# A change to a kernel

A Trainium2 kernel in raw Bass. Each change is traced through the code before it is run; then its result is given, and at the end why.

## The inputs

From the reference program:

~~~python
D_MODEL = 1024
BATCH = 1
SEQ = 256
DEPTH = 1
NSA_HEADS = 8
NSA_KV_GROUPS = 2
NSA_HPG = NSA_HEADS // NSA_KV_GROUPS
NSA_HEAD_DIM = 64
CMP_BLOCK = 32
CMP_STRIDE = 16
CMP_HIDDEN = 256
SLC_BLOCK = 64
SLC_TOPK = 16
WINDOW = 512
Q_BLOCK = 128
GDN_HEADS = 4
GDN_HEAD_DIM = 128
GDN_CONV = 4
GDN_CHUNK = 64
N_EXPERTS = 32
TOP_K = 4
D_EXPERT = 1024
SWIGLU_LIMIT = 7.0
SWIGLU_ALPHA = 1.702
MOE_ROW_BLOCK = 256
EPS = 1e-6
NEG = -1e30
NSA_WIDTH = NSA_HEADS * NSA_HEAD_DIM
NSA_KV_WIDTH = NSA_KV_GROUPS * NSA_HEAD_DIM
GDN_WIDTH = GDN_HEADS * GDN_HEAD_DIM
MIX_WIDTH = NSA_WIDTH + GDN_WIDTH
IN_SPLITS = (NSA_WIDTH, NSA_KV_WIDTH, NSA_KV_WIDTH, NSA_KV_WIDTH, NSA_KV_WIDTH, NSA_KV_WIDTH,
             NSA_KV_WIDTH, 3 * NSA_HEADS, 3 * GDN_WIDTH, GDN_WIDTH, GDN_HEADS, GDN_HEADS)
IN_WIDTH = sum(IN_SPLITS)
kernel_name = 'hybrid_nsa_gdn_moe_block'
~~~

The reference program's inputs, by name, type and shape:

~~~text
x: float32 [1, 256, 1024]
attn_norm_g: float32 [1, 1024]
w_in: float32 [1, 1024, 3360]
nsa_q_norm_g: float32 [1, 64]
nsa_kc_norm_g: float32 [1, 64]
nsa_ks_norm_g: float32 [1, 64]
nsa_kw_norm_g: float32 [1, 64]
cmp_k_pos: float32 [1, 32, 64]
cmp_k_w1: float32 [1, 2048, 256]
cmp_k_b1: float32 [1, 256]
cmp_k_w2: float32 [1, 256, 64]
cmp_k_b2: float32 [1, 64]
cmp_v_pos: float32 [1, 32, 64]
cmp_v_w1: float32 [1, 2048, 256]
cmp_v_b1: float32 [1, 256]
cmp_v_w2: float32 [1, 256, 64]
cmp_v_b2: float32 [1, 64]
nsa_out_norm_g: float32 [1, 512]
gdn_conv_w: float32 [1, 4, 1536]
gdn_a_log: float32 [1, 4]
gdn_dt_bias: float32 [1, 4]
gdn_out_norm_g: float32 [1, 128]
w_out: float32 [1, 1024, 1024]
ffn_norm_g: float32 [1, 1024]
router_w: float32 [1, 1024, 32]
router_b: float32 [1, 32]
exp_w_gate: float32 [1, 32, 1024, 1024]
exp_b_gate: float32 [1, 32, 1024]
exp_w_up: float32 [1, 32, 1024, 1024]
exp_b_up: float32 [1, 32, 1024]
exp_w_down: float32 [1, 32, 1024, 1024]
exp_b_down: float32 [1, 32, 1024]
~~~

## The kernel

This version passes the check below. Parts that the changes do not touch are left out, as marked.

~~~python
from contextlib import ExitStack
import concourse.bass as bass
from concourse import mybir
F32 = mybir.dt.float32
I32 = mybir.dt.int32
ACT = mybir.ActivationFunctionType
ALU = mybir.AluOpType
AX = mybir.AxisListType
P = 128
SEQ = 256
D = 1024
T2 = SEQ // P
KC = D // P
# ... lines 14 to 17 left out
NE = 32
# ... lines 19 to 22 left out
PAIRS = NE // 2
BODY = 5
LAPS = 6
TURNS = (PAIRS - 1) // BODY
CHUNKS = 12
# ... lines 28 to 30 left out
C_ID = 0
C_IO = C_ID + P
C_ONE = C_IO + CAP
# ... lines 34 to 41 left out
C_END = C_CX + 2 * 16
# ... lines 43 to 51 left out
B_AL = B_RB + NE
B_DT = B_AL + 4
B_END = B_DT + 4
B_B1 = 0
B_B2 = B_B1 + 256
B_CEND = B_B2 + 2 * DH
SLABS = ["c", "b", "a", "q1", "q0", "q2", "z", "w1k", "w1v", "wo_nsa", "wo_gdn"]
PIECES = {"c": 2, "wo_nsa": 2}
QKV = [2, 3, 0, 1, 4, 5]
# ... lines 61 to 67 stand in the diff
def slab_plan():
    uses, landed, plan = [0] * SLOTS, [0] * SLOTS, {}
    for i, name in enumerate(SLABS):
        s = i % FRONT_SLOTS
        landed[s] += 16 * PIECES.get(name, 1)
        plan[name] = (s, landed[s], uses[s])
        uses[s] += 1
# ... lines 75 to 81 left out
def pe_front_order():
# ... lines 83 to 85 left out
    for i, (t, b, g) in enumerate(attn_steps()):
        if i == 3:
            j += [("nat", 0, 1), ("nat", 1, 1), ("qT", 1), ("kT", 1)]
        elif i == 5:
            j += [("xT", 0, 1), ("xT", 1, 1), ("kk", 0), ("kk", 1), ("nat", 0, 0), ("nat", 1, 0)]
        elif i == 6:
            j += [("cmpT",)]
        elif i == 7:
# ... lines 94 to 104 left out
    for lv in range(1, LEVELS):
        for t in range(T2):
            j += [("P", lv, t), ("UT", lv - 1, t)] if lv > 1 else []
        j += fill[lv]
        for t in range(T2):
            j += [("TP" if lv < LEVELS - 1 else "PU", lv, t)]
        if lv == 4:
# ... lines 112 to 124 stand in the diff
        plan[job] = (b, used[b])
        used[b] += 1
    return plan
def hybrid_block(nc, a, out):
    slab, front_uses, front_landed = slab_plan()
    bank = bank_plan()
    fulls, seen = {}, [0] * 8
    for job in pe_front_order():
        if job not in LAST_USER:
            seen[bank[job][0]] += 1
            fulls[job] = seen[bank[job][0]]
    ctx = ExitStack()
    with ctx:
        def sb(name, cols, dt=F32):
            return ctx.enter_context(nc.sbuf_tensor(name, [P, cols], dt))
        sems = {}
        def sem(name):
            if name not in sems:
                sems[name] = ctx.enter_context(nc.semaphore(name))
            return sems[name]
# ... lines 145 to 148 left out
        nsa = sb("nsa", 8192 + 2048)
        rB = nsa[:, 8192:]
        late = {8: nsa[:, 6144:]}
        tables = sb("tables", C_ONE + 4096)
        late[9] = tables[:, C_ONE:]
        cst = tables[:, 0:C_END]
        bc = tables[:, C_END:C_END + B_END]
        rw = tables[:, C_END + B_END:C_END + B_END + KC * NE]
        vnew_ = tables[:, C_ONE + 3072:]
        assert C_END + B_END + KC * NE <= C_ONE + 3072
# ... lines 159 to 174 left out
        gain = nsa[:, 3904:4928]
        ident = cst[:, C_ID:C_ID + P]
        ones = cst[:, C_ONE:C_ONE + P]
        xt = x[:, :].rearrange("p (t d) -> p t d", t=T2)
        h = rA[:, :].rearrange("p (t d) -> p t d", t=T2)
        hT = rB[:, :].rearrange("p (c t) -> p c t", c=KC)
# ... lines 181 to 201 left out
        ub = nsa[:, 0:1024].rearrange("p (t n) -> p t n", t=T2)
        uc = nsa[:, 1024:1344].rearrange("p (t n) -> p t n", t=T2)
        nrm = nsa[:, 1344:2880].rearrange("p (t h d) -> p t h d", t=T2, h=12)
        z = nsa[:, 2880:3904].rearrange("p (t h d) -> p t h d", t=T2, h=4)
        qT = nsa[:, 3904:4928].rearrange("p (k t) -> p k t", k=4)
        kbd = nsa[:, 4928:6976].rearrange("p (b g q s) -> p b g q s", b=2, g=2, q=2)
        pcT = nsa[:, 6976:7488]
        vcb = nsa[:, 7488:7616]
        kcb = nsa[:, 7616:7680].rearrange("p (g q c) -> p g q c", g=2, q=2)
        pc = nsa[:, 7680:7936].rearrange("p (h g c) -> p h g c", h=4, g=2)
        smc = [nsa[:, 7936 + 128 * t:8064 + 128 * t].rearrange("p (h c) -> p h c", h=8) for t in range(T2)]
        pr = [attn[:, 1024 * i:1024 * i + 1024].rearrange("p (h s) -> p h s", h=4) for i in range(2)]
        def pT(t, g):
            if t == 0:
                v = attn[:, 2048 + 512 * g:2560 + 512 * g]
            else:
                v = (attn[:, 2048:3072], nsa[:, 1344:2368])[g]
# ... lines 219 to 228 left out
        def stat(n):
            pos_[0] += n
            assert pos_[0] <= 664
            return st[:, pos_[0] - n:pos_[0]]
        ssx, ssx2 = stat(T2), stat(T2)
        sc32 = stat(64).rearrange("p (t n) -> p t n", t=T2)
        gdt = stat(8).rearrange("p (t n) -> p t n", t=T2)
        gg = stat(8).rearrange("p (t n) -> p t n", t=T2)
        gcs = stat(8).rearrange("p (t n) -> p t n", t=T2)
        glast = stat(4)
        eal = stat(4)
        ssq = stat(16).rearrange("p (t n) -> p t n", t=T2)
        ssn = stat(24).rearrange("p (t n) -> p t n", t=T2)
        ssk = stat(1)
        sso = stat(8).rearrange("p (t n) -> p t n", t=T2)
        rsn = stat(T2)
        mx = [stat(4), stat(4)]
        den = [stat(4), stat(4)]
        mc, dc = stat(8), stat(8)
        lgp = stat(2 * (NE + 4)).rearrange("p (t n) -> p t n", t=T2)
        lg = lgp[:, :, 0:NE]
        rest = stat(2 * (NE + 4)).rearrange("p (t n) -> p t n", t=T2)
# ... lines 251 to 256 stand in the diff
        gsum = stat(2)
# ... lines 258 to 263 stand in the diff
        m_sg = nsa[:, 2048:2560]
        m_gs = m_g
        m_uc = nsa[:, 2560:3072]
        m_act = m_sg
        m_aT = nsa[:, 3072:3584]
        m_y = nsa[:, 3584:4608]
        m_selw = nsa[:, 4608:4864].rearrange("p (t n) -> p t n", t=T2)
        m_selwT = nsa[:, 4864:5120].rearrange("p (t n) -> p t n", t=T2)
        m_sel = [nsa[:, 5120 + 128 * i:5248 + 128 * i].rearrange("p (t n) -> p t n", t=T2) for i in range(2)]
        m_eb = [nsa[:, 5376 + 64 * i:5440 + 64 * i] for i in range(2)]
        m_gT = nsa[0:NE, 5504:5760].rearrange("p (t n) -> p t n", t=T2)
        ps = [ctx.enter_context(nc.psum_tensor(f"bank{b}", [P, 512], F32)) for b in range(8)]
        bG, bU, bA, bT1, bT2, bD, bS0, bS1 = ps
        scatter_bank = ((bS0, bT2), (bS1, bT1))
# ... lines 278 to 283 left out
        def signal_of(job):
            if job in LAST_USER:
                s, _, uses = slab[LAST_USER[job]]
                return freed[s], uses + 1
            b = bank[job][0]
            return bank_full[b], fulls[job]
        def full(eng, job):
            eng.wait_ge(*signal_of(job))
            return ps[bank[job][0]]
        def read(ins, job):
            ins.then_inc(bank_read[bank[job][0]], 1)
        def copied(eng, job):
            b, n = bank[job]
            eng.wait_ge(bank_read[b], n + 1)
        def chunk(r, turn, j):
            k = j % SLOTS
            s = EXPERT_RING[k]
            lap = r * ((6 * NE + SLOTS - 1 - k) // SLOTS) + turn * LAPS + j // SLOTS
            return s, lap + front_uses[s], lap * 16 + (front_landed[s] + 16)
        def used(eng, r, turn, j):
            s, uses, _ = chunk(r, turn, j)
# ... lines 305 to 320 left out
        def _(sp):
            cols = {"q0": 1304, "q1": 1816, "q2": 2328, "b": 512, "a": 0, "z": 2840}
            def load(name):
                s, _, uses = slab[name]
# ... lines 325 to 327 left out
                v = dst.rearrange("p (c n) -> p c n", c=KC)
                if name in cols:
                    sp.dma_start(v, wi[:, :, cols[name]:cols[name] + 512]).then_inc(landed[s], 16)
                elif name == "c":
                    sp.dma_start(v[:, :, 0:280], wi[:, :, 1024:1304]).then_inc(landed[s], 16)
                    sp.dma_start(v[:, :, 280:288], wi[:, :, 3352:3360]).then_inc(landed[s], 16)
                elif name in ("w1k", "w1v"):
# ... lines 335 to 337 left out
                elif name == "wo_gdn":
# ... lines 339 to 349 left out
            sp.dma_start(xt[:, 0, :], xi[0]).then_inc(sem("x0_landed"), 16)
            sp.dma_start(gain, a["attn_norm_g"][0].partition_broadcast(P)).then_inc(sem("gain_landed"), 16)
            sp.dma_start(xt[:, 1, :], xi[1]).then_inc(sem("x1_landed"), 16)
            sp.dma_start(cst[:, 0:C_ONE], a["const_table"][:, 0:C_ONE]).then_inc(sem("ident_landed"), 16)
# ... lines 354 to 357 left out
            sp.dma_start(cst[:, C_ONE:], a["const_table"][:, C_ONE:]).then_inc(sem("const_landed"), 16)
# ... lines 359 to 386 left out
            for i, nm in enumerate(("exp_b_down", "exp_b_gate", "exp_b_up")):
                sp.dma_start(btab[NE * i:NE * (i + 1), :], a[nm][0]).then_inc(sem("btab_landed"), 16)
            for name in SLABS[5:]:
                load(name)
            def chunks(r, turn, lo, hi):
                for j in range(lo, hi):
                    s, uses, _ = chunk(r, turn, j)
                    sp.wait_ge(freed[s], uses)
                    sp.dma_start(ringv(s), wexp[j % 6 // 2][turn * (2 * BODY) + j // 6, j % 2]).then_inc(landed[s], 16)
            def last_chunk():
                s, uses, _ = chunk(0, TURNS - 1, CHUNKS * (BODY + 1) - 1)
# ... lines 398 to 414 left out
            with sp.Fori(1, ROUNDS) as r:
                with sp.If(most > r * CAP):
# ... lines 417 to 421 left out
                    sp.dma_start(out[0].rearrange("(t p) d -> p t d", p=P), xt).then_inc(sem("out_written"), 16)
            sp.wait_ge(sem("out_written"), 4 * 16)
        @block.tensor
        def _(pe):
            order = iter(pe_front_order())
            def take(job):
                nxt = next(order)
                assert nxt == job, (nxt, job)
                b, n = bank[job]
                if n > 0:
                    pe.wait_ge(bank_read[b], n)
                return ps[b]
            def done(ins, job):
                ins.then_inc(signal_of(job)[0], 1)
# ... lines 436 to 443 left out
            def natural(job, t, name, n):
                s, val, _ = slab[name]
# ... lines 446 to 453 left out
            def qkv(i):
                s, val, _ = slab[f"q{i // 2}"]
# ... lines 456 to 524 left out
            def values(p):
                t, b, _ = steps[2 * p]
# ... lines 527 to 605 left out
            def cmp_output():
                copied(pe, ("hidT",))
                pe.wait_ge(sem("w2_landed"), 32)
                o = take(("cmp2",))
# ... lines 610 to 613 left out
                done(m, ("cmp2",))
            def cmp_keys_turned():
                pe.wait_ge(sem("kcn_ready"), 1)
                o = take(("kcT",))
                done(pe.transpose(o[0:64, 0:64], kcn[0:64, :], ident[0:64, 0:64]), ("kcT",))
            def cmp_scores(t):
                copied(pe, ("kcT",))
                o = take(("sc", t))
# ... lines 622 to 624 left out
                done(m, ("sc", t))
            def cmp_weights(t):
                pe.wait_ge(sem("pc_ready"), t + 1)
                o = take(("pcT", t))
                for k in range(4):
                    m = pe.transpose(o[0:64, k * P:(k + 1) * P], two_heads(pc[:, k, :, :]), ident)
                done(m, ("pcT", t))
            def cmp_values(t):
                copied(pe, ("pcT", t))
                pe.wait_ge(sem("vc_ready"), 1)
                done(pe.matmul(ps[6 + t][:, :], vcb[0:64, :], pcT[0:64, :], start=False, stop=True,
                               skip_group_check=True), ("OT", t))
            for lv in range(1, LEVELS):
# ... lines 638 to 643 left out
                elif lv == 3:
                    cmp_output()
                elif lv == 4:
                    cmp_keys_turned()
                elif lv == 6:
                    cmp_weights(0)
                for t in range(T2):
                    copied(pe, ("P", lv, t))
                    if lv > 1:
                        copied(pe, ("UT", lv - 1, t))
# ... lines 654 to 659 left out
                elif lv == 4:
                    cmp_scores(0)
                    cmp_scores(1)
            def token_norm(t):
                pe.wait_ge(sem("mixn_ready"), t + 1)
                copied(pe, ("OT", t))
                o = take(("ss", t))
                for k in range(4):
                    m = pe.matmul(o[:, 0:1], osq[:, t, k, :], ones[:, 0:1], start=(k == 0), stop=(k == 3))
                done(m, ("ss", t))
            def project(name, t, n):
                lo, sl = {"yg": (4, "wo_gdn"), "yn": (0, "wo_nsa")}[name]
                s, val, _ = slab[sl]
                w = ringv(s).rearrange("p (k n) -> p k n", k=4)
                pe.wait_ge(landed[s], val)
                if lo:
                    copied(pe, ("oT", t))
                else:
                    pe.wait_ge(sem("mixn_ready"), t + 1)
                o = take((name, t, n))
# ... lines 680 to 682 left out
                done(m, (name, t, n))
            def turn_gdn(t):
                pe.wait_ge(sem("og_ready"), t + 1)
                turn4(("oT", t), lambda hd: og[:, t, hd, :])
            def turn_x2(t, i):
                copied(pe, ("yg", t, i)), copied(pe, ("yn", t, i))
                turn4(("x2T", t, i), lambda c: xt[:, t, (4 * i + c) * P:(4 * i + c + 1) * P])
# ... lines 690 to 701 stand in the diff
            copied(pe, ("PU", LEVELS - 1, 1))
            pe.wait_ge(sem("kgd_ready"), 1)
            heads(("wT",), [kg], [invU[1]])
            cmp_values(0)
            cmp_weights(1)
            copied(pe, ("uv",))
            pe.wait_ge(sem("qg_ready"), 1)
# ... lines 709 to 711 left out
            copied(pe, ("s1",)), copied(pe, ("wT",)), copied(pe, ("nat", 1, 2))
# ... lines 713 to 718 left out
            copied(pe, ("v1",))
            heads(("o", 1), [qg, qkm4[:, 1]], [S1, vnew[:, 1]])
            project("yn", 1, 0)
            project("yn", 1, 1)
            project("yg", 0, 0)
            turn_gdn(1)
            project("yg", 0, 1)
            project("yg", 1, 0)
# ... lines 727 to 741 stand in the diff
                        rows = slice(NE * (w + 1), NE * (w + 2))
                        pe.matmul(o[64 * fh:64 * fh + 64, :], m_eb[buf][rows, :], btab[rows, 512 * fh:512 * fh + 512],
                                  start=True, stop=False, skip_group_check=True)
            banks_out(0, 1)
            pe.wait_ge(sem("btab_landed"), 48)
            pe.wait_ge(sem("eb_ready"), 1)
            biases(0)
            strict = cst[:, C_STR:C_STR + P]
            pe.wait_ge(sem("mask_ready"), 1)
            o = take(("pos",))
            pe.matmul(o[:, 0:NE], strict, chosen[:, 0, :], start=True, stop=True)
            pe.matmul(o[:, NE:3 * NE].rearrange("p (w n) -> p w n", w=2), ones,
                      bcast(chosen[:, 0:1, :], [P, 2, NE]), start=True, stop=False, skip_group_check=True)
            pe.wait_ge(sem("mask_ready"), T2)
# ... lines 756 to 761 stand in the diff
                pe.wait_ge(sem("sel_ready"), m + 1)
                if not first:
                    pe.wait_ge(sem("hg_read"), m)
                for t in range(T2):
                    for hf in range(2):
                        i = pe.matmul(bA[64 * hf:64 * hf + 64, :], m_sel[buf][:, t, :], h2[:, t, 512 * hf:512 * hf + 512],
                                      start=(t == 0), stop=(t == 1), skip_group_check=True)
                i.then_inc(sem("gathered"), 1)
            def turn_rows(m, first=False):
# ... lines 771 to 773 left out
                for j in range(4):
                    i = pe.transpose(bT1[:, j * P:(j + 1) * P], m_hg[:, j * P:(j + 1) * P], ident)
                i.then_inc(sem("rows_turned"), 1)
            def stream(o, r, turn, j0, lhs, opens=False, pieces=False):
                for j in (j0, j0 + 1):
                    s, _, val = chunk(r, turn, j)
# ... lines 780 to 783 left out
                    for c in range(4):
                        if apart and c < 3:
                            pe.wait_ge(sem(f"piece_landed{c}"), 16)
                        elif apart:
# ... lines 788 to 790 left out
                        for fh in range(2):
                            i = pe.matmul(o[64 * fh:64 * fh + 64, :], lt, w[:, c, 512 * fh:512 * fh + 512],
                                          start=(opens and cc == 0), stop=(cc == 7), skip_group_check=True)
# ... lines 794 to 796 left out
            def pair(r, turn, i, head=False, opens=False, last=False):
                it = r * PAIRS + turn * BODY + i
                j0 = CHUNKS * i
                for par in range(2):
# ... lines 801 to 809 left out
                    if par == 0:
                        pe.wait_ge(sem("selw_ready"), it + 1)
                        for t in range(T2):
                            i = pe.transpose(bS0[:, t * P:(t + 1) * P], m_selw[:, t, :], ident)
                            if opens:
                                i = pe.transpose(bS0[0:NE, (2 + t) * P:(3 + t) * P], gates[:, t, 0:NE], ident)
                        i.then_inc(sem("selw_turned"), 1)
                    pe.wait_ge(sem("act_ready"), n + 1)
                    for j in range(4):
                        i = pe.transpose(bT2[:, j * P:(j + 1) * P], m_act[:, j * P:(j + 1) * P], ident)
# ... lines 820 to 825 left out
                for hf, y_ready in enumerate(("y0_read", "y1_read")):
                    pe.wait_ge(sem(y_ready), it * 2 + 2)
                    for t in range(T2):
                        i = pe.matmul(scatter_bank[hf][t][:, :], m_selwT[:, t, :], m_y[:, 512 * hf:512 * hf + 512],
                                      start=True, stop=not opens)
                        if opens:
                            i = pe.matmul(scatter_bank[hf][t][:, :], m_gT[0:NE, t, :], btab[0:NE, 512 * hf:512 * hf + 512],
# ... lines 833 to 840 stand in the diff
                    pair(0, turn, i)
            for i in range(1, BODY + 1):
                pair(0, TURNS - 1, i, opens=(i == 1), last=(i == BODY))
            pe.wait_ge(sem("counts_ready"), 1)
            most = pe.value_load(cnt_i[0:1, 0:1], min_val=0, max_val=SEQ)
            with pe.Fori(1, ROUNDS) as r:
                with pe.If(most > r * CAP):
                    gather(0, r * (NE + 1))
                    turn_rows(r * (NE + 1))
# ... lines 850 to 854 left out
        def _(act):
            nchain = [0]
            def link(ins):
                nchain[0] += 1
                ins.then_inc(sem("act_chain"), 1)
                act.wait_ge(sem("act_chain"), nchain[0])
            def act_(o, i, f, **k):
                return nc.scalar.activation(o, i, f, **k)
            def copy(o, i):
                return nc.scalar.activation(o, i, ACT.Copy)
# ... lines 865 to 867 left out
            def evac(job, dst, src):
                for d_, s_ in zip(dst, src):
                    ins = copy(d_, s_)
                read(ins, job)
# ... lines 872 to 874 left out
            for t in range(T2):
                act.wait_ge(sem(f"x{t}_landed"), 16)
                act_(h[:, t, :], xt[:, t, :], ACT.Square, accum_out=ssx[:, t:t + 1]).then_inc(sem("ssx_ready"), 1)
# ... lines 878 to 885 left out
            read(copy(vT[:, :], o[:, 0:V_END]), ("vecT",))
# ... lines 887 to 939 left out
            for i, (t, b, g) in enumerate(steps):
# ... lines 941 to 967 left out
                elif i == 4:
                    silu(0)
                elif i == 6:
                    silu(2)
                if i < len(PROJ):
# ... lines 973 to 975 left out
                    else:
                        o = full(act, ("uz", j))
                        read(act_(z[:, j], o[:, :].rearrange("p (h d) -> p h d", h=4), ACT.Silu), ("uz", j))
                if i == 3:
                    root(ssq[:, :, 4:8], "ssq_ready", "sqq_ready", 1)
                elif i == 5:
# ... lines 982 to 985 left out
            def ev_OT(t):
                o = full(act, ("OT", t))
                copy(oraw[:, t], o[:, :].rearrange("p (h n) -> p h n", h=4))
                read(act_(osq[:, t], o[:, :].rearrange("p (h n) -> p h n", h=4), ACT.Square), ("OT", t))
            for lv in range(1, LEVELS):
# ... lines 991 to 994 left out
                if lv == 1:
                    copied(act, ("hid",))
                    act_(hid, hid, ACT.Gelu_apprx_tanh).then_inc(sem("hid_ready"), 1)
                elif lv == 2:
# ... lines 999 to 1002 left out
                elif lv == 3:
                    root(ssk[0:64, :], "ssk_ready", "sqk_ready")
                elif lv == 4:
# ... lines 1006 to 1008 left out
                elif lv == 5:
# ... lines 1010 to 1012 left out
                elif lv == 6:
# ... lines 1014 to 1016 left out
            read(nc.scalar.mul(nwT, o[:, :].rearrange("p (h d) -> p h d", h=4), -1.0), ("wT",))
# ... lines 1018 to 1031 left out
            def kept(t, i):
                copy(place_of_runs(h2[:, t, :])[:, i], rows_of_runs(xt[:, t, :])[:, i]).then_inc(sem("h2_ready"), 1)
            def x2_out(t, i):
                evac4(("x2T", t, i), x2T[:, 4 * i:4 * i + 4, t * P:(t + 1) * P])
            copied(act, ("yg", 0, 1))
            act_(nsa[:, 0:1024], xt[:, 0, :], ACT.Square, accum_out=ssx2[:, 0:1]).then_inc(sem("ssx2_ready"), 1)
            x2_out(0, 0)
            x2_out(0, 1)
# ... lines 1040 to 1045 stand in the diff
            act_(nsa[:, 1536:2048], xt[:, 1, 512:1024], ACT.Square, accum_out=ssx2[:, 1:2]).then_inc(sem("ssx2_ready"), 1)
            x2_out(1, 1)
            root(ssx2[:, 1:2], "msx2_ready", "rms2_ready", 2)
            kept(1, 1)
            act.wait_ge(sem("lgm_ready"), 1)
            act_(lg, lg, ACT.Exp).then_inc(sem("lge_ready"), 1)
            def rows_out(m, first=False):
                act.wait_ge(sem("gathered"), m + 1)
                if not first:
                    act.wait_ge(sem("rows_turned"), m)
                copy(m_hg, bA[:, :]).then_inc(sem("hg_read"), 1)
            def pair(r, turn, i, opens=False):
                it = r * PAIRS + turn * BODY + i
                for par in range(2):
# ... lines 1060 to 1064 left out
                    if par == 0:
                        act.wait_ge(sem("selw_turned"), it + 1)
                        if opens:
                            copy(m_gT, bS0[0:NE, 256:512].rearrange("p (t n) -> p t n", t=T2))
                        copy(m_selwT, bS0[:, 0:256].rearrange("p (t n) -> p t n", t=T2)).then_inc(sem("selwT_read"), 1)
                    act.wait_ge(sem("act_turned"), n + 1)
                    copy(m_aT, bT2[:, :]).then_inc(sem("aT_read"), 1)
                    used(act, r, turn, CHUNKS * i + 6 * par + 5)
                    copy(m_y[64 * par:64 * par + 64, 0:512], bD[0:64, :]).then_inc(sem("y0_read"), 1)
# ... lines 1074 to 1082 left out
            with act.Fori(1, ROUNDS) as r:
                with act.If(most > r * CAP):
                    rows_out(r * (NE + 1))
# ... lines 1086 to 1090 left out
        def _(pool):
            nchain = [0]
            def link(ins):
                nchain[0] += 1
                ins.then_inc(sem("pool_chain"), 1)
                pool.wait_ge(sem("pool_chain"), nchain[0])
            G = nc.gpsimd
            told = {}
            def link_as(ins, name):
                told[name] = told.get(name, 0) + 1
                ins.then_inc(sem(name), 1)
                pool.wait_ge(sem(name), told[name])
            link_as(G.memset(cin[:, :, 0:3], 0.0), "cin_zeroed")
            for v in (vcb, kcb, pc):
                link(G.memset(v, 0.0))
            link_as(G.memset(kbd, 0.0), "zeroed")
            pool.wait_ge(sem("rw_landed"), 16)
# ... lines 1108 to 1113 stand in the diff
            link_as(G.tensor_tensor(kd, qkn[:, 0, 4:8, :], bcast(glast.unsqueeze(2), [P, 4, HD]), ALU.mult), "kgd_ready")
            pool.wait_ge(sem("const_landed"), 16)
            for lv in range(1, LEVELS):
                mask = bcast(cst[:, C_LV + (lv - 1) * P:C_LV + lv * P].unsqueeze(1), [P, 4, P])
                for t in range(T2):
                    if lv == 1:
                        copied(pool, ("kk", t))
                    elif lv == 2:
# ... lines 1122 to 1124 left out
                    link_as(G.tensor_tensor(Lm[lv % 2][:, t], bst4[:, t], mask, ALU.mult), "Lm_ready")
                if lv == 1:
                    full(pool, ("uz", 1))
                    copied(pool, ("cmpT",))
                    for v in range(2):
                        link(G.memset(cx[:, v, :, :, NCMP:16], 0.0))
                    link(G.memset(hid, 0.0))
                    link(G.memset(hidT, 0.0))
                    for v in range(2):
                        for g in range(2):
                            pairs = cz[:, v, g, :].rearrange("p (c j i) -> p j c i", j=8, i=2)[:, :, :, 0]
                            for u in range(2):
                                rows = vT[:, V_POS + 16 * v + 8 * u:V_POS + 16 * v + 8 * u + 8].unsqueeze(2)
                                ins = G.tensor_tensor(cx[:, v, 8 * u:8 * u + 8, g, 0:NCMP],
                                                      pairs[:, :, u:u + NCMP], bcast(rows, [P, 8, NCMP]), ALU.add)
                                if (v, g, u) == (1, 1, 1):
                                    link_as(ins, "cx_ready")
                                else:
                                    link(ins)
                if lv == 2:
                    copied(pool, ("xT", 1, 0))
                    link_as(G.tensor_tensor(qg, qg, qkT[:, 0:4, P:2 * P], ALU.mult), "qg_ready")
                elif lv == 3:
                    pool.wait_ge(sem("late_rows"), 16 * LATE_ROWS)
                    for t in range(T2):
                        copied(pool, ("uz", t))
                        link_as(G.tensor_tensor(z[:, t], z[:, t], bcast(bc[:, B_GDN:B_GDN + HD].unsqueeze(1), [P, 4, HD]),
                                                ALU.mult), "z_ready")
            for t in range(T2):
                copied(pool, ("OT", t))
                link_as(G.tensor_tensor(mixT[:, 0:4, t * P:(t + 1) * P], oraw[:, t],
                                        bcast(vT[:, V_OUTG:V_OUTG + 4].unsqueeze(2), [P, 4, P]), ALU.mult), "mixn_ready")
        @block.vector
        def _(dve):
            nchain = [0]
            V = nc.vector
            def link(ins):
                nchain[0] += 1
                ins.then_inc(sem("dve_chain"), 1)
                dve.wait_ge(sem("dve_chain"), nchain[0])
            told = {}
            def link_as(ins, name):
                told[name] = told.get(name, 0) + 1
                ins.then_inc(sem(name), 1)
                dve.wait_ge(sem(name), told[name])
            def link_read(ins, job):
                read(ins, job)
                copied(dve, job)
            def rstd(ap, n, wait, sqrt, name=None):
                link_as(V.tensor_scalar(ap, ap, 1.0 / n, EPS, ALU.mult, ALU.add), wait)
                dve.wait_ge(sem(sqrt), told[wait])
                if name:
                    link_as(V.reciprocal(ap, ap), name)
# ... lines 1178 to 1181 left out
            for t in range(T2):
# ... lines 1183 to 1185 left out
                link_as(V.scalar_tensor_tensor(out=h[:, t, :], in0=xt[:, t, :], scalar=ssx[:, t:t + 1], in1=gain,
                                               op0=ALU.mult, op1=ALU.mult), "h_ready")
            for t in range(T2):
                o = full(dve, ("hT", t, 1))
                read(V.tensor_copy(hT[:, 4:8, t * P:(t + 1) * P], h4(o[:, :])), ("hT", t, 1))
            def conv(i):
                copied(dve, ("qkv", i))
                for tap in range(4):
                    for u in range(2):
# ... lines 1195 to 1199 left out
                        else:
                            ins = V.scalar_tensor_tensor(out=cv[:, m, :], in0=src, scalar=w, in1=cv[:, m, :],
# ... lines 1202 to 1240 left out
            def nsa_norm(t):
# ... lines 1242 to 1248 left out
                for lo, n, row in ((0, 8, 0), (8, 2, 1), (10, 2, 2)):
                    gains = bc[:, B_G3 + row * DH:B_G3 + (row + 1) * DH].unsqueeze(1)
                    ins = V.tensor_tensor(nrm[:, t, lo:lo + n, :], nrm[:, t, lo:lo + n, :], bcast(gains, [P, n, DH]),
# ... lines 1252 to 1331 left out
            def cmp_weights(t):
# ... lines 1333 to 1341 left out
                for g in range(2):
                    ins = V.tensor_tensor(pc[:, :, g, 0:16], smc[t][:, 4 * g:4 * g + 4, :],
                                          bcast(dc[:, 4 * g:4 * g + 4].unsqueeze(2), [P, 4, 16]), ALU.mult)
                link_as(ins, "pc_ready")
            for lv in range(1, LEVELS):
                if lv == 1:
# ... lines 1348 to 1353 left out
                    for v in range(2):
                        r0 = 64 * v
                        ins = V.tensor_tensor(hid[r0:r0 + 32, :], hid[r0:r0 + 32, :], o[r0 + 32:r0 + 64, 0:256], ALU.add)
# ... lines 1357 to 1371 left out
                elif lv == 3:
                    o = full(dve, ("cmp2",))
                    link_read(V.tensor_tensor(kv2[0:64, :], o[0:64, 0:128], bcc[0:64, B_B2:B_B2 + 128], ALU.add), ("cmp2",))
                    link(V.tensor_tensor(kcn[0:64, :], kv2[0:64, 0:64], kv2[0:64, 0:64], ALU.mult))
                    link(V.tensor_reduce(ssk[0:64, :], kcn[0:64, :], AX.X, ALU.add))
                    rstd(ssk[0:64, :], DH, "ssk_ready", "sqk_ready")
                    link_as(V.scalar_tensor_tensor(out=kcn[0:64, :], in0=kv2[0:64, 0:64], scalar=ssk[0:64, :],
# ... lines 1379 to 1381 left out
                    link_as(ins, "vc_ready")
            def new_values(t, job):
                ov = h4(full(dve, job)[:, :])
                link_read(V.tensor_tensor(vnew[:, t], ov, bcast(sc32[:, t, 28:32].unsqueeze(2), [P, 4, HD]), ALU.mult), job)
            def nsa_rstd(t):
                o = full(dve, ("ss", t))
                link_read(V.tensor_copy(rsn[:, t:t + 1], o[:, 0:1]), ("ss", t))
                rstd(rsn[:, t:t + 1], 512, "rsn_ready", "rsn_sqrt")
            def gdn_squares(t):
                copied(dve, ("o", t))
                link(V.tensor_tensor(osc[:, t], og[:, t], og[:, t], ALU.mult))
                link(V.tensor_reduce(sso[:, t, :], osc[:, t], AX.X, ALU.add))
            def gdn_out(t):
# ... lines 1395 to 1397 left out
                link_as(V.tensor_tensor(og[:, t], og[:, t], z[:, t], ALU.mult), "og_ready")
            def add_nsa(t, n):
                o = full(dve, ("yn", t, n))
                xs = xt[:, t, n * 512:(n + 1) * 512]
                link_read(V.scalar_tensor_tensor(out=xs, in0=o[:, :], scalar=rsn[:, t:t + 1], in1=xs,
                                                 op0=ALU.mult, op1=ALU.add), ("yn", t, n))
            def add_gdn(t, n):
                o = full(dve, ("yg", t, n))
                xs = xt[:, t, n * 512:(n + 1) * 512]
                link_read(V.tensor_tensor(xs, xs, o[:, :], ALU.add), ("yg", t, n))
            def second_rstd(t):
                dve.wait_ge(sem("ssx2_ready"), 2 * t + 1)
                if t == 0:
                    link_as(V.tensor_scalar(ssx2[:, 0:1], ssx2[:, 0:1], 1.0 / D, EPS, ALU.mult, ALU.add), "msx2_ready")
                else:
                    link_as(V.scalar_tensor_tensor(out=ssx2[:, 1:2], in0=ssx2[:, 1:2], scalar=1.0 / D, in1=ssx2h,
                                                   op0=ALU.mult, op1=ALU.add), "msx2_ready")
                dve.wait_ge(sem("rms2_ready"), t + 1)
                link(V.reciprocal(ssx2[:, t:t + 1], ssx2[:, t:t + 1]))
            def first_half_square():
                dve.wait_ge(sem("ssx2_ready"), 2)
                link(V.tensor_scalar(ssx2h, ssx2h, 1.0 / D, EPS, ALU.mult, ALU.add))
            def logits(t):
                o = full(dve, ("lg", t))
                link_read(V.scalar_tensor_tensor(out=lg[:, t, :], in0=o[:, 0:NE], scalar=ssx2[:, t:t + 1],
                                                 in1=bc[:, B_RB:B_RB + NE], op0=ALU.mult, op1=ALU.add), ("lg", t))
            def choose(t):
                link(V.max(m8[:, t, :], lg[:, t, :]))
                link(V.memset(m8[:, t, 4:8], -PAD))
                link(V.match_replace(rest[:, t, :], m8[:, t, :], lgp[:, t, :], PAD))
                link_as(V.tensor_tensor(chosen[:, t, :], rest[:, t, 0:NE], lg[:, t, :], ALU.not_equal), "mask_ready")
# ... lines 1429 to 1444 left out
            link(V.memset(gates, 0.0))
            link(V.memset(lgp[:, :, NE:], -PAD))
            def one_hot(buf, e):
                V.tensor_tensor(m_eb[buf], bcast(cst[:, bass.ds(e + (C_ID + NE), 1)], [P, CAP]),
                                bcast(cst[:, bass.ds(e + (C_ID + 2 * NE), 1)], [P, CAP]), ALU.add)\
                    .then_inc(sem("eb_ready"), 1)
            one_hot(0, 0)
# ... lines 1452 to 1460 stand in the diff
            o = full(dve, ("pos",))
            link(V.scalar_tensor_tensor(out=posm[:, :, 0:NE], in0=o[:, 0:64].rearrange("p (t n) -> p t n", t=T2),
                                        scalar=1.0, in1=chosen, op0=ALU.add, op1=ALU.mult))
            iota = cst[:, C_IO:C_IO + CAP]
            def select(buf, e):
                for t in range(T2):
                    ins = V.tensor_scalar(m_sel[buf][:, t, :], iota, posm[:, t, bass.ds(e, 1)], ssx2[:, t:t + 1],
# ... lines 1468 to 1475 left out
            def pair(r, turn, i, head=False):
                it = r * PAIRS + turn * BODY + i
                e0 = turn * (2 * BODY) + 2 * i
                for par in range(2):
# ... lines 1480 to 1497 left out
                    V.scalar_tensor_tensor(out=m_act.rearrange("p (c q) -> p q c", c=4),
                                           in0=m_uc.rearrange("p (q c) -> p q c", c=4), scalar=1.0,
                                           in1=m_gs.rearrange("p (q c) -> p q c", c=4), op0=ALU.add, op1=ALU.mult)\
# ... lines 1501 to 1506 left out
                for hf in range(2):
                    for t in range(T2):
                        dve.wait_ge(sem("scattered"), it * 4 + (2 * hf + t + 1))
                        xs = xt[:, t, 512 * hf:512 * hf + 512]
                        V.tensor_tensor(xs, xs, scatter_bank[hf][t][:, :], ALU.add).then_inc(sem("added"), 1)
            select(0, 0)
            dve.wait_ge(sem("gain2_landed"), 16)
            link_read(V.tensor_reduce(cmax, full(dve, ("pos",))[:, 64:96], AX.X, ALU.max), ("pos",))
            link_as(V.tensor_copy(cnt_i[:, :], cmax), "counts_ready")
            dve.wait_ge(sem("lge_ready"), 1)
            link(V.tensor_tensor(lg, lg, chosen, ALU.mult))
            link(V.tensor_reduce(gsum, lg, AX.X, ALU.add))
            link(V.reciprocal(gsum, gsum))
            link(V.tensor_tensor(gates[:, :, 0:NE], lg, bcast(gsum.unsqueeze(2), [P, T2, NE]), ALU.mult))
# ... lines 1521 to 1526 left out
            with dve.Fori(1, ROUNDS) as r:
                with dve.If(most > r * CAP):
                    dve.wait_ge(sem("out_written"), (r + 3) * 16)
                    dve.wait_ge(sem("gathered"), r * (NE + 1))
                    V.tensor_scalar(posm, posm, float(-CAP), None, ALU.add).then_inc(sem("shifted"), 1)
# ... lines 1532 to 1534 left out
                    turned_out(0, r * (NE + 1))
# ... lines 1536 to 1583 left out
~~~

## The check

Each version is built for the chip and then run in the instruction-level simulator with its race detector on. The run must end, and the outputs must be finite and agree with the reference within bounds. A version can fail by a data race, a semaphore race, a deadlock, NaN or inf, wrong values, a read of memory that it has not written, or a refusal by the build. The simulator fills memory that was never written with NaN and refuses most reads of bytes that still belong to an earlier tile. The race detector takes semaphore waits and drains, with what follows from them, as order. Queue order serves between TensorE's matmuls and transposes, except in the row-tile case below; on another engine it does not order a compute instruction's write after an earlier compute instruction's read, whatever the distance. It also counts as data races, when nothing orders them, two engines on one PSUM bank and 32-partition quadrant, reads included; two matmuls from different row tiles of one tiling mode into one bank and quadrant; and two Pool instructions in which different Q7 cores both read or both write the same 16 partitions, the cores being counted from each operand's start partition. A wait on an engine's compute instruction covers its earlier compute instructions. Most reads of SBUF or PSUM bytes last written under another tensor's name are refused, padding included.

## Change 1, to the kernel above

~~~diff
--- before.py
+++ after.py
@@ -61,7 +61,8 @@
 LAST_USER = {("qkv", 1): "q0", ("qkv", 3): "q1", ("qkv", 5): "q2", ("uc", 1): "c", ("ub", 1): "b", ("ua", 1): "a",
              ("uz", 1): "z", ("hid",): "w1v", ("yg", 1, 1): "wo_gdn", ("yn", 1, 1): "wo_nsa",
              ("s1",): "qk_turned", ("ss", 1): "attention", ("o", 1): "scan", ("oT", 1): "inverse",
-             ("lg", 1): "turned_input", ("pos",): "tables"}
+             ("lgT", 1): "turned_input", ("pos",): "tables"}
+BANKS = {("lg", 1): 4, ("pos",): 5}
 REGIONS = {"qk_turned": 4, "attention": 5, "inverse": 6, "scan": 7, "turned_input": 8, "tables": 9}
 EXPERT_RING = [3, 0, 4, 5, 7, 1, 6, 2, 8, 9]
 assert len(EXPERT_RING) == SLOTS and CHUNKS * BODY == SLOTS * LAPS and 1 + BODY * TURNS == PAIRS
@@ -112,13 +113,15 @@
             j += [("sc", 0), ("sc", 1)]
     j += [("uv",), ("wT",), ("pcT", 1), ("s1",), ("o", 0), ("v1",), ("ss", 0), ("yn", 0, 0), ("ss", 1), ("oT", 0), ("yn", 0, 1),
           ("o", 1), ("yn", 1, 0), ("yn", 1, 1), ("yg", 0, 0), ("oT", 1), ("yg", 0, 1),
-          ("yg", 1, 0), ("x2T", 0, 0), ("x2T", 0, 1), ("x2T", 1, 0), ("yg", 1, 1), ("lg", 0), ("x2T", 1, 1), ("lg", 1), ("pos",)]
+          ("yg", 1, 0), ("x2T", 0, 0), ("x2T", 0, 1), ("x2T", 1, 0), ("lgT", 0), ("yg", 1, 1), ("lg", 0), ("x2T", 1, 1), ("lgT", 1), ("lg", 1), ("pos",)]
     return j
 def bank_plan():
     used, plan, turn = [0] * 8, {}, 0
     for job in pe_front_order():
         if job[0] == "OT":
             b = 6 + job[1]
+        elif job in BANKS:
+            b = BANKS[job]
         else:
             b = turn % 6
             turn += 1
@@ -251,6 +254,7 @@
         m8 = stat(16).rearrange("p (t n) -> p t n", t=T2)
         chosen = stat(64).rearrange("p (t n) -> p t n", t=T2)
         ssx2h = stat(1)
+        fold = stat(NE)
         g2 = stat(8).rearrange("p (h c) -> p h c", h=2)
         posm = stat(2 * (NE + 1)).rearrange("p (t n) -> p t n", t=T2)
         gates = stat(2 * (NE + 1)).rearrange("p (t n) -> p t n", t=T2)
@@ -258,6 +262,7 @@
         cmax = stat(1)
         h2 = h
         x2T = hT
+        lgT = nsa[:, 2048:2304].rearrange("p (t n) -> p t n", t=T2)
         m_hg = nsa[:, 0:512]
         m_hT = [nsa[:, 512:1024], nsa[:, 1024:1536]]
         m_g = nsa[:, 1536:2048]
@@ -690,12 +695,21 @@
             def router(t, half):
                 pe.wait_ge(sem("rw_ready"), 1)
                 copied(pe, ("x2T", t, half))
-                o = ps[bank["lg", t][0]] if half else take(("lg", t))
-                for c in range(4 * half, 4 * half + 4):
-                    m = pe.matmul(o[:, 0:NE], x2T[:, c, t * P:(t + 1) * P], rw[:, c * NE:(c + 1) * NE],
-                                  start=(c == 0), stop=(c == KC - 1))
+                o = ps[bank["lgT", t][0]] if half else take(("lgT", t))
+                for g in range(4):
+                    c = 4 * half + g
+                    m = pe.matmul(o[32 * g:32 * g + 32, 0:P], rw[:, c * NE:(c + 1) * NE], x2T[:, c, t * P:(t + 1) * P],
+                                  start=(half == 0), stop=(half == 1), skip_group_check=True)
                 if half:
-                    done(m, ("lg", t))
+                    done(m, ("lgT", t))
+            def choice(t):
+                pe.wait_ge(sem("fold_ready"), 1)
+                copied(pe, ("lgT", t))
+                o = take(("lg", t))
+                done(pe.matmul(o[:, 0:NE], lgT[:, t, :], fold, start=True, stop=True), ("lg", t))
+            def keep_busy(n):
+                for _ in range(n):
+                    pe.matmul(bS1[:, 0:256], ident, xt[:, 0, 0:256], start=True, stop=True, skip_group_check=True)
             copied(pe, ("PU", LEVELS - 1, 0))
             copied(pe, ("nat", 0, 2))
             heads(("uv",), [invU[0]], [v4[:, 0]])
@@ -727,15 +741,21 @@
             turn_x2(0, 0)
             turn_x2(0, 1)
             turn_x2(1, 0)
+            router(0, 0)
+            router(0, 1)
             project("yg", 1, 1)
-            router(0, 0)
-            turn_x2(1, 1)
-            router(0, 1)
-            router(1, 0)
-            router(1, 1)
             def banks_out(*bs):
                 for b in bs:
                     pe.wait_ge(bank_read[b], max(n for bb, n in bank.values() if bb == b) + 1)
+            banks_out(7)
+            choice(0)
+            keep_busy(2)
+            turn_x2(1, 1)
+            router(1, 0)
+            keep_busy(1)
+            router(1, 1)
+            keep_busy(1)
+            choice(1)
             def biases(buf):
                 for fh in range(2):
                     for w, o in enumerate((bG, bU)):
@@ -756,6 +776,7 @@
             pe.matmul(o[:, NE:2 * NE], strict, chosen[:, 1, :], start=False, stop=True, skip_group_check=True)
             m = pe.matmul(o[:, 2 * NE:3 * NE], ones, chosen[:, 1, :], start=False, stop=True, skip_group_check=True)
             done(m, ("pos",))
+            keep_busy(2)
             banks_out(2, 3)
             pe.wait_ge(sem("h2_ready"), 3)
             def gather(buf, m, first=False):
@@ -833,8 +854,10 @@
                                           start=False, stop=True)
                         i.then_inc(sem("scattered"), 1)
             gather(0, 0, first=True)
+            keep_busy(2)
             turn_rows(0, first=True)
-            banks_out(4, 5, 6, 7)
+            keep_busy(2)
+            banks_out(4, 5, 6)
             pair(0, 0, 0, head=True)
             with pe.Fori(0, TURNS - 1) as turn:
                 for i in range(1, BODY + 1):
@@ -1040,6 +1063,7 @@
             root(ssx2[:, 0:1], "msx2_ready", "rms2_ready", 1)
             act_(nsa[:, 1024:1536], xt[:, 1, 0:512], ACT.Square, accum_out=ssx2h).then_inc(sem("ssx2_ready"), 1)
             x2_out(1, 0)
+            read(copy(lgT[:, 0, :], full(act, ("lgT", 0))[:, 0:P]), ("lgT", 0))
             copy(place_of_runs(h2[:, 0, :]), rows_of_runs(xt[:, 0, :])).then_inc(sem("h2_ready"), 1)
             kept(1, 0)
             copied(act, ("yg", 1, 1))
@@ -1108,6 +1132,9 @@
             copied(pool, ("vecT",))
             rw8 = rw[:, :].rearrange("p (c n) -> p c n", c=KC)
             link_as(G.tensor_tensor(rw8, rw8, bcast(vT[:, V_FG:V_FG + 8].unsqueeze(2), [P, KC, NE]), ALU.mult), "rw_ready")
+            link(G.tensor_tensor(fold, cst[:, C_ID:C_ID + NE], cst[:, C_ID + NE:C_ID + 2 * NE], ALU.add))
+            link(G.tensor_tensor(fold, fold, cst[:, C_ID + 2 * NE:C_ID + 3 * NE], ALU.add))
+            link_as(G.tensor_tensor(fold, fold, cst[:, C_ID + 3 * NE:C_ID + 4 * NE], ALU.add), "fold_ready")
             pool.wait_ge(sem("decay_ready"), 1)
             pool.wait_ge(sem("kn_ready"), T2)
             link(G.tensor_tensor(kg, qkn[:, 1, 4:8, :], bcast(gcs[:, 1, :].unsqueeze(2), [P, 4, HD]), ALU.mult))
@@ -1452,9 +1479,10 @@
             second_rstd(0)
             first_half_square()
             add_gdn(1, 1)
-            second_rstd(1)
             logits(0)
             choose(0)
+            second_rstd(1)
+            link_read(V.tensor_copy(lgT[:, 1, :], full(dve, ("lgT", 1))[:, 0:P]), ("lgT", 1))
             logits(1)
             choose(1)
             link_as(V.tensor_tensor(lg, lg, bcast(m8[:, :, 0:1], [P, T2, NE]), ALU.subtract), "lgm_ready")
~~~

### Trace

1. The diff, hunk by hunk.
- `LAST_USER`: region 8 (`turned_input`) is now released by `("lgT", 1)`. `BANKS` pins `("lg", 1)` to bank 4 and `("pos",)` to bank 5.
- `pe_front_order` gains `("lgT", 0)` and `("lgT", 1)` and moves `("lg", 0)` and `("yg", 1, 1)`. `bank_plan` honours `BANKS`.
- `fold = stat(NE)`: 32 columns. `lgT = nsa[:, 2048:2304]`.
- `router` writes four 32-partition strips of one bank. `choice` folds them with a matmul. `keep_busy` writes results that nobody reads into bank 7.
- The PE sequence is reordered, `banks_out(7)` comes earlier, and the later call becomes `banks_out(4, 5, 6)`.
- ACT copies `lgT[:, 0]`. Pool builds `fold` and signals `fold_ready`. DVE moves `second_rstd(1)` after `choose(0)` and copies `lgT[:, 1]`.

2. Does `take` still match the plan? From `yg 1 0` on, PE takes x2T 00, 01, 10, then `router(0, 0)` takes lgT 0. Next come yg 11, lg 0 in `choice(0)`, x2T 11, lgT 1 in `router(1, 0)`, lg 1, pos. The list in `j +=` has the same order, so the assertion holds.

3. Banks. The first turn number depends on left-out lines, so let `yg 1 0` have bank k. Then, mod 6, x2T 00, 01, 10 have k+1 to k+3, lgT 0 has k+4, yg 11 has k+5, lg 0 has k, x2T 11 has k+1, lgT 1 has k+2. lg 1 is 4 and pos is 5. Could `take` wait on a read that comes later? lg 0 needs yg 10 read, lgT 0 needs oT 1, yg 11 needs yg 01, x2T 11 needs x2T 00, and lgT 1 needs x2T 01; none depends on the job that waits. If lgT 1 shares bank 4 or 5 with lg 1 or pos, its DVE read precedes `choice(1)` through `copied(pe, ("lgT", t))`. Each new job has exactly one `read`, so the bank counts stay whole.

4. `banks_out(0, 1)` comes before pos. A pos in bank 0 or 1 would hang there; the pin to 5 rules that out. `banks_out(2, 3)` needs neither lg 1 nor pos. `banks_out(4, 5, 6)` waits for lg 1's read in `logits(1)` and for pos's read in the `cmax` reduction, both on DVE before its first pair. No cycle closes here.

5. Router arithmetic. For half 0, g = 0..3 gives c = 0..3; half 1 gives c = 4..7. The output `o[32 * g:32 * g + 32, 0:P]` has `lhsT` of 128 by 32 and `rhs` of 128 by 128, so M = 32 and N = 128. Does one strip's `start=True` erase another's bits? The Trainium skill's PSUM page makes the zero region the bank times the written quadrants, so each strip clears only itself. Half 1 with `start=False` adds. All four strips use the full 128 rows, so there are no differing row tiles; the tensor-engine page permits column positions 0, 32, 64 and 96.

6. Fold arithmetic. `fold` is the sum of `ident` columns n, 32+n, 64+n, 96+n, so fold[p, n] is 1 where p mod 32 equals n. `choice` computes lgT.T @ fold: token by expert, the sum over g of the partial sums. That is the full sum over eight chunks, in fp32. The value matches the old logits up to summation order.

7. Who writes `fold` before its read? Three Pool operations, each chained by `link`, the last by `link_as(..., "fold_ready")`; PE waits `fold_ready` 1. The operands are SBUF with equal partitions, legal for Pool. Has `ident` landed for Pool? Pool waits `copied(pool, ("vecT",))`, a PE product evacuated by ACT. PE's own wait on `ident_landed` is in left-out lines, and so is the vecT job. Nothing printed contradicts the order.

8. The stat assertion. The sums are: ssx, ssx2 4; sc32 68; gdt, gg, gcs 92; glast, eal 100; ssq 116; ssn 140; ssk 141; sso 149; rsn 151; mx, den 167; mc, dc 183; lgp 255; rest 327; m8 343; chosen 407; ssx2h 408; fold 440; g2 448; posm 514; gates 580; gsum 582; cmax 583. The limit is 664. The start of `pos_` and any later stat lie in left-out lines; 81 columns of slack remain on the printed ones.

9. `lgT` at nsa 2048:2304 overlaps `nrm`, `pT(1, 1)` and later `m_sg`. Could an older read be open? PE reads of `pT` precede lgT 0 on the PE queue, and ACT waits on lgT 0's completion, which covers them. `nrm` feeds the turned queries and keys, upstream of those matmuls. Could a newer write come early? The ACT scratch squares end at 2048; `m_sg` is produced after pair 0's gate matmul, which PE issues after `choice(1)` and whose completion covers that read. ACT writes half 0, DVE half 1, and PE waits for each through `copied`.

10. Region 8. lgT 1's last matmul is the last reader of x2T (nsa from 8192). lg 1 reads only nsa 2048:2304 and st, outside `late[8]`, so releasing one job earlier exposes nothing. DVE's `full(dve, ("lgT", 1))` waits `freed[8]` at uses+1; the next expert user of slot 8 needs pair work that depends on DVE passing here. lg 1 now leaves `LAST_USER` and gets a bank_full count of its own through `fulls`.

11. `keep_busy`. It writes bank 7, columns 0:256. Bank 7's only front job is OT 1, read by ACT's copy and Square; `banks_out(7)` waits for that read before the first call. Afterwards only scatter matmuls (PE, later in its queue) and DVE adds behind `scattered` touch it. Is `xt[:, 0, 0:256]` stable? `turn_x2(0, 0)` already waited for yg 00 and yn 00. The next writer of those bytes is the scatter add, which waits on a later PE instruction. `ident` lies below C_ONE, so the `tables` slot does not overwrite it. Dropping bank 7 from the later call loses nothing.

12. Deadlock across ACT and DVE. ACT: root(0) needs DVE `second_rstd(0)`; then the half square, which feeds `first_half_square`; x2_out(1, 0); lgT 0 copy; h2; wait for yg 11. PE: lgT 0 needs only x2T 00 and 01 and `rw_ready`, then it projects yg 11, then waits for lgT 0's copy. DVE: `add_gdn(1, 1)` precedes `logits(0)`. So yg 11 is read without lg 0, and lg 0 arrives without yg 11's read. `second_rstd(1)` needs `ssx2_ready` 3, which ACT raises after yg 11; ACT asks nothing of lg 0 before that. x2T 11 then reaches `router(1, 1)`, and DVE copies lgT 1 after root(1), which ACT serves after x2_out(1, 1). All chains move.

13. DVE hazards after the move. `logits(0)` reads `ssx2[:, 0:1]`, whose reciprocal is linked. `choose(0)` links each step. `logits(1)` follows the linked `lgT` copy and the linked reciprocal of column 1. `mask_ready` still counts t 0 then t 1. The lgT 1 copy takes a single PSUM input and writes fp32 to SBUF, which is legal.

14. Weighing. The riskiest new access is the reuse of bank 7 by `keep_busy`, closed by `banks_out(7)` ahead of `choice(0)`; next is the lgT window, closed by `copied(pe, ("lgT", t))` and the full waits. What stays open is the ident order for Pool and the stat origin, both in left-out lines and neither pointing to a fault. The forecast is a pass.

Verdict before the run: it passes the check (chance of passing: 85 in 100).

### Result

The version passed the check. It also gave the right result on a Trainium2 chip.

## Why change 1 passed

A near version deadlocked:

~~~text
DeadlockException: Deadlock detected!
simulate(): machine quiescent with 11 timeline(s) still parked — deadlock:
  Core 0: PE waits for DVE, DVE waits for PE.
  The program has branches, so an instruction said to be still to come may never run.
  Core 0: PE is stuck at I-1824 (EventSemaphore, just before kernel.py:760): bank_read1 (Sem109) is 23 and must be >= 24. DVE I-6814 (TensorReduce, kernel.py:1539) would add 1, but comes 4 instructions after I-6808, where DVE is stuck.
[cut]
~~~

From that version to this one:

~~~diff
--- before.py
+++ after.py
@@ -62,5 +62,6 @@
              ("uz", 1): "z", ("hid",): "w1v", ("yg", 1, 1): "wo_gdn", ("yn", 1, 1): "wo_nsa",
              ("s1",): "qk_turned", ("ss", 1): "attention", ("o", 1): "scan", ("oT", 1): "inverse",
-             ("lg", 1): "turned_input", ("pos",): "tables"}
+             ("lgT", 1): "turned_input", ("pos",): "tables"}
+BANKS = {("lg", 1): 4, ("pos",): 5}
 REGIONS = {"qk_turned": 4, "attention": 5, "inverse": 6, "scan": 7, "turned_input": 8, "tables": 9}
 EXPERT_RING = [3, 0, 4, 5, 7, 1, 6, 2, 8, 9]
@@ -120,4 +121,6 @@
         if job[0] == "OT":
             b = 6 + job[1]
+        elif job in BANKS:
+            b = BANKS[job]
         else:
             b = turn % 6
~~~

The delicate place is the bank given to `("pos",)`. `banks_out(0, 1)` waits, for each bank, for the largest planned `n` plus 1, and it does so before `o = take(("pos",))`. If pos lies in bank 0 or 1, PE waits for a read of a result it has not yet produced. That rule comes from the code.

The two `lgT` jobs advance `turn % 6` by two. The near version has no `BANKS`. Its message shows PE with `bank_read1` at 23, needing 24, and the missing increment in a DVE TensorReduce. That fits the `cmax` reduction, the instruction that does `link_read` on pos, so pos sat in bank 1 with a planned `n` of 23. DVE's park at I-6808 is likely `full(dve, ("pos",))`; the message does not name that line.

Counting back from pos in bank 1, `yg 1 0` is bank 3, and unpinned lg 1 would be bank 0. In the kernel before the change the same count gives lg 1 bank 4 and pos bank 5, so `BANKS = {("lg", 1): 4, ("pos",): 5}` restores both. Of the printed `banks_out` calls, only `banks_out(4, 5, 6)`, which comes after pos is issued, then waits for the pos read. lg 1 in bank 0 alone would not have hung, since `choice(1)` precedes the wait. The key change in `LAST_USER` does not explain this message.

The trace in hindsight. Step 4 decided it: it says a pos in bank 0 or 1 would hang at `banks_out(0, 1)` and that the pin rules it out, exactly the near version's failure.

Step 12 is false where it says "lgT 0 needs only x2T 00 and 01 and `rw_ready`". `take(("lgT", 0))` also waits for the read of oT 1, as step 3 counts, and `turn_x2(1, 0)` with its waits stands earlier in the PE queue. The deadlock conclusion survives.

Step 1 is false where it says that `pe_front_order` moves `("lg", 0)` and `("yg", 1, 1)`. The diff only inserts the two `lgT` jobs, and the other jobs keep their order. The banks counted in step 3 use the right list.

The stat total of 583 and slack of 81 recount correctly. Step 7 (ident landed for Pool) and step 8 (start of `pos_`) rested on left-out lines; the pass settles both for the simulator, and the chip gave the right result. Step 3 left bank k open; the message fixes it at 3.

To carry over. When jobs are added to a round-robin bank plan, recompute the bank of every later job and compare it with each wait that drains named banks before that job is issued.
